# A change to a kernel

A Trainium2 kernel in raw Bass. Each change is traced through the code before it is run; then its result is given, and at the end why.

## The inputs

From the reference program:

~~~python
D_MODEL = 1024
BATCH = 1
SEQ = 1024
DEPTH = 2
DEC_BATCH = 8
DEC_SEQ = 4
PAST_LEN = 4096
PAGE_SIZE = 128
EPS = 1e-6
POOL_GROUPS = 4
POOL_GC = 64
POOL_W = POOL_GROUPS * POOL_GC
POOL_WINDOWS = (2, 4, 8, 16)
POOL_BUF = 15
MLA_H = 8
Q_LORA = 256
KV_LORA = 128
NOPE = 64
ROPE_DIM = 32
V_DIM = 64
MLA_W = MLA_H * V_DIM
ROPE_BASE = 10000.0
MLA_SCALE = (NOPE + ROPE_DIM) ** -0.5
Q_BLOCK = 128
GLA_H = 4
GLA_DK = 32
GLA_DV = 64
GLA_W = GLA_H * GLA_DV
GATE_RANK = 16
GATE_TAU = 16.0
GLA_CHUNK = 64
IN_WIDTHS = (POOL_W, Q_LORA, KV_LORA, ROPE_DIM, GLA_H * GLA_DK, GLA_H * GLA_DK, GLA_W, GATE_RANK, GLA_W)
IN_SPLITS = tuple(int(s) for s in np.cumsum(IN_WIDTHS)[:-1])
P_IN = sum(IN_WIDTHS)
MIX_W = POOL_W + MLA_W + GLA_W
N_MEM = 256
X_H = 4
X_HD = 128
X_W = X_H * X_HD
N_GROUPS = 4
EXP_PER_GROUP = 8
N_EXPERTS = N_GROUPS * EXP_PER_GROUP
TOP_K = 2
D_EXPERT = 256
MOE_BLOCK = 128
kernel_name = 'hybrid_pool_mla_gla_hiermoe_step'
~~~

The reference program's inputs, by name, type and shape:

~~~text
x_prompt: float32 [1, 1024, 1024]
x_sample: float32 [8, 4, 1024]
mem_prompt: float32 [1, 256, 1024]
cache_ckv: float32 [2, 320, 128, 128]
cache_kpe: float32 [2, 320, 128, 32]
page_table: int32 [8, 32]
state_pool: float32 [2, 8, 15, 256]
state_gla: float32 [2, 8, 4, 32, 64]
cache_mem_k: float32 [2, 8, 256, 4, 128]
cache_mem_v: float32 [2, 8, 256, 4, 128]
g_mix: float32 [2, 1024]
w_in: float32 [2, 1024, 1456]
w_pool: float32 [2, 4, 64, 64]
pool_scale: float32 [2, 256]
g_qn: float32 [2, 256]
w_uq: float32 [2, 256, 768]
g_kvn: float32 [2, 128]
w_uk: float32 [2, 128, 8, 64]
w_uv: float32 [2, 128, 8, 64]
w_gk2: float32 [2, 16, 128]
b_gk: float32 [2, 128]
g_gla: float32 [2, 64]
w_out: float32 [2, 1024, 1024]
g_x: float32 [2, 1024]
g_mem: float32 [2, 1024]
w_xq: float32 [2, 1024, 512]
w_xk: float32 [2, 1024, 512]
w_xv: float32 [2, 1024, 512]
w_xo: float32 [2, 512, 1024]
g_ffn: float32 [2, 1024]
w_rg: float32 [2, 1024, 4]
b_rg: float32 [2, 4]
w_re: float32 [2, 1024, 32]
b_re: float32 [2, 32]
w_eg: float32 [2, 32, 1024, 256]
w_eu: float32 [2, 32, 1024, 256]
w_ed: float32 [2, 32, 256, 1024]
g_final: float32 [1024]
~~~

## The kernel

This version passes the check below. Parts that the changes do not touch are left out, as marked.

~~~python
from contextlib import ExitStack
import numpy as np
import concourse.bass as bass
from concourse import mybir
F32 = mybir.dt.float32
I32 = mybir.dt.int32
U8 = mybir.dt.uint8
ALU = mybir.AluOpType
ACT = mybir.ActivationFunctionType
AX = mybir.AxisListType.X
P = 128
DEPTH, D, SEQ, DB, DT = 2, 1024, 1024, 8, 4
KT = D // P
ND = DB * DT
TOK = SEQ + ND
# ... lines 16 to 18 left out
EPS = 1e-6
H, NOPE, ROPE, VD = 8, 64, 32, 64
QK = NOPE + ROPE
MLA_SCALE = float(QK) ** -0.5
# ... lines 23 to 28 left out
PAST = PAGES * PAGE
KROW = 32
BLK = PAST // P
XH, XHD, NMEM = 4, 128, 256
X_SCALE = float(XHD) ** -0.5
NG, EPG, NE, DE = 4, 8, 32, 256
CAP = 128
OVER = 16
NBLK = NE + OVER
WE = KT * 2 * DE + DE // P * D
NR = NG + NE
# ... lines 40 to 46 stand in the diff
IN_MT, OUT_MT, XK_MT, XQ_MT, XO_MT = 8, 8, 4, 4, 8
RING = 4
RING_USES = IN_MT + OUT_MT + XK_MT + XQ_MT + XO_MT // 2
_c = {}
# ... lines 51 to 57 stand in the diff
_v = {}
_at = 0
for _n, _w in (("g_mix", 8), ("g_x", 8), ("g_ffn", 8), ("g_mem", 8), ("g_qn", 2), ("g_kvn", 1), ("b_gk", 1),
# ... lines 61 to 64 left out
def constants():
    c = np.zeros((P, NCONST), np.float32)
    def put(name, a):
        at, w = _c[name]
        c[:, at:at + w] = np.asarray(a, np.float32).reshape(-1, w) if np.ndim(a) == 2 else a
    i = np.arange(P)
    put("ident", np.eye(P))
    put("ones", 1.0)
    put("causal", np.where(i[None, :] <= i[:, None], 0.0, NEG))
# ... lines 74 to 83 stand in the diff
    put("colbatch", np.broadcast_to(col.reshape(1, -1), (P, DB * ND)))
    w = np.array([[WINDOWS[2 * k + p // 64] for k in range(2)] for p in range(P)], np.float32)
    put("pool_inv", 1.0 / w)
    n = np.arange(1, 17, dtype=np.float32)[None, None, :]
    put("pool_fix", (w[:, :, None] / np.minimum(n, w[:, :, None])).reshape(P, -1))
    put("iota32", np.broadcast_to(np.arange(NE)[None, :] - NE, (P, NE)))
# ... lines 90 to 95 stand in the diff
    ang = (pos[None, :] * inv[:, None].astype(np.float32)).astype(np.float32)
    cos, sin = np.cos(ang), np.sin(ang)
    rope = np.stack([np.concatenate([cos, cos]), np.concatenate([-sin, sin])], 1).astype(np.float32)
    s, t = np.arange(P)[:, None], np.arange(P)[None, :]
    masks = [((s // (2 * z) == t // (2 * z)) & (s % (2 * z) < z) & (t % (2 * z) >= z)) for z in LEVELS]
    return c, rope, np.stack(masks, 1).astype(np.float32)
def build(nc, ins, outs):
    with ExitStack() as ctx:
# ... lines 104 to 106 left out
        def sem(name):
            s = ctx.enter_context(nc.semaphore(name))
            sems.append(s)
            return s
# ... lines 111 to 116 left out
        W = KT * TOK
        pages, page_i, page_f = sb("pages", [P, DB], I32), sb("page_i", [P, DB], I32), sb("page_f", [P, DB])
        nmax = sb("nmax", [P, 2, 2])
# ... lines 120 to 123 left out
        ps = ctx.enter_context(nc.psum_tensor("ps", [P, 8, 512], F32))
        def view(at, *shape):
            n = int(np.prod(shape))
            v = arena[:, at:at + n]
            names = [f"a{k}" for k in range(len(shape))]
            if len(shape) == 1:
                return v
            return v.rearrange(f"p ({' '.join(names)}) -> p {' '.join(names)}",
                               **{n_: s for n_, s in zip(names[1:], shape[1:])})
        MIX, XN, PR, VG = 0, W, 2 * W, 3 * W
        SC = 3 * W + (NT + 1) * 512
        def con(name, rows=P):
            at, w = _c[name]
            return consts[0:rows, at:at + w]
# ... lines 138 to 140 left out
        ident, ones = con("ident"), con("ones")
        mix = view(MIX, KT, TOK)
# ... lines 143 to 153 left out
        dsum = view(MIX + 7 * TOK + 304, 2, 2, DB, POOL_BUF + DT)
        wpool = view(SC, 2, P)
        wgk = view(MIX + 4928, P)
        q_h = view(XN, 2, TOK)
# ... lines 158 to 164 stand in the diff
        qswap = view(S2, TOK)
        pt = view(S2 + TOK, 2, 512)
        w_h = view(S2 + TOK + 1024, 2, 384)
# ... lines 168 to 171 left out
        ckv_new, kr_new, ckv_tok = view(keep, ND), view(keep + 32, ND), view(keep + 64, P)
# ... lines 173 to 185 left out
        g_eb, g_ek = ([view(S2 + at + k, P) for at in (256, 2336)] for k in (0, P))
        g_qe, g_kt, g_ktt = view(S2 + 512, 2, P), view(S2 + 768, 2, P), view(S2 + 1024, 2, P)
        g_o, g_sq, g_tmp = view(S2 + 1280, 2, GW), view(S2 + 1792, GW), view(S2 + 2048, GW)
        g_last, g_ms = view(S2 + 2304, 2, DB), view(S2 + 2320, 2, GH)
# ... lines 190 to 199 stand in the diff
        mem_r, mv = view(SC + 6144, NMEM), view(MIX + 7 * TOK, 2, 512)
        qt, xon = view(XN, 2, XH, P), view(XN + 1024, 2, XH, XHD)
        kd, vd = view(XN + 2048, 2, XH, NMEM), view(XN + 4096, 2, 2, 512)
        d_qm = view(XN + 6144, XH, DB, ND)
# ... lines 204 to 211 left out
        e_all, oh1, oh2, both, r_tmp, rank = (view(R + 324 + 288 * k, NT + 1, NE) for k in range(6))
# ... lines 213 to 236 left out
        act_step, dve_step, pool_step = sem("act_step"), sem("dve_step"), sem("pool_step")
# ... lines 238 to 252 left out
        at_done, at_free, g_spread = sem("at_done"), sem("at_free"), sem("g_spread")
        kt_done, kt_evac, st_done, st_ready = sem("kt_done"), sem("kt_evac"), sem("st_done"), sem("st_ready")
# ... lines 255 to 263 stand in the diff
        mstd_ready, mnorm_ready, mv_done, mv_evac = sem("mstd_ready"), sem("mnorm_ready"), sem("mv_done"), sem("mv_evac")
        qt_ready = sem("qt_ready")
# ... lines 266 to 285 left out
            def mark(self, ins):
                self.n += 1
                return ins.then_inc(self.sem, 1)
            def sync(self):
                self.eng.wait_ge(self.sem, self.n)
# ... lines 291 to 430 left out
        def _(pe):
            pe.wait_ge(setup, 80)
            with pe.Fori(0, DEPTH) as l:
# ... lines 434 to 509 left out
                def proj(q, k, b):
                    bank = 4 + b
# ... lines 512 to 545 left out
                with pe.Fori(0, H // 2) as i:
                    for p in range(2):
# ... lines 548 to 563 left out
                        def values(qb, used):
                            for g, s in enumerate(used):
                                pe.wait_ge(tp_free[s % 2], n9 + s // 2 + 1)
                                for kb in range(4 * g, min(4 * g + 4, qb + 1)):
                                    if qb % 4 == 0 and kb == 0:
                                        pe.wait_ge(y_free, 4 * i + 2 * p + qb // 4 + 1)
                                    mm = pe.matmul(ps[:, 6 + qb // 4, (qb % 4) * P:(qb % 4 + 1) * P], v_h[:, p, kb, :],
                                                   pt[:, s % 2, (kb - 4 * g) * P:(kb - 4 * g + 1) * P],
                                                   start=kb == 0, stop=kb == qb)
                            if qb % 4 == 3:
                                mm.then_inc(y_done, 1)
# ... lines 575 to 594 left out
                pe.sem_inc(at_done, 1)
                pe.sem_inc(o_done, 1)
                def levels(p, first, w, idx):
                    for j, lv in enumerate(idx):
                        pe.wait_ge(at_free, first + j + 1)
# ... lines 600 to 603 left out
                def tile(i, p):
# ... lines 605 to 614 left out
                    pe.transpose(ps[:, 7, 0:P], g_kt[:, p, :], ident).then_inc(kt_done, 1)
# ... lines 616 to 637 left out
                pe.transpose(ps[0:ND, 7, 0:P], g_kt[:, 0, 0:ND], ident).then_inc(kt_done, 1)
# ... lines 639 to 653 left out
                pe.wait_ge(o_norm, NT + 2)
                pe.wait_ge(ot_evac, NT + 2)
                for k in range(2):
# ... lines 657 to 724 stand in the diff
                stage_end(pe, 4)
                linear(1, IN_MT, 2, mix)
# ... lines 727 to 916 left out
        def _(act):
            step = Steps(act, act_step)
            act.wait_ge(setup, 80)
            with act.Fori(0, DEPTH) as l:
# ... lines 921 to 927 left out
                def roots(src, r, width, count, base, ready, done):
                    for c in range(count):
                        act.wait_ge(ready, base + c + 1)
                        act.activation(r[:, c * width:(c + 1) * width], src[:, c, 0:width], ACT.Sqrt,
                                       bias=EPS).then_inc(done, 1)
# ... lines 933 to 947 left out
                act.activation(rstd[:, 1, :].rearrange("p (c n) -> p c n", c=NCH), ps[:, NCH:2 * NCH, 0:CH], ACT.Sqrt,
                               bias=EPS).then_inc(lat_std, 1)
# ... lines 950 to 952 left out
                for t in range(NT + 1):
# ... lines 954 to 959 left out
                    if t == 2:
                        act.wait_ge(z_done, 1)
                        act.wait_ge(kr_ready, 1)
                        act.activation(la.rearrange("p (c n) -> p c n", c=NCH), ps[:, 0:NCH, 0:CH], ACT.Identity,
                                       bias=gain("b_gk")).then_inc(z_evac, 1)
# ... lines 965 to 1016 left out
                act.wait_ge(w_full[0], 16 * (H // 2 + 1))
                act.wait_ge(w_full[1], 16 * (H // 2 + 1))
                act.sem_inc(o_evac, 2)
                act.sem_inc(ot_evac, 1)
                def exps(n, p, w, lv):
# ... lines 1022 to 1026 left out
                    if w == P:
                        step.mark(act.activation(g_ek[p], g_b[:, p, :], ACT.Exp, scale=-1.0, bias=g_b[:, p, P - 1:P]))
                        act.activation(g_last[:, p, 0:1], g_b[:, p, P - 1:P], ACT.Exp).then_inc(g_exp, 1)
                    else:
                        step.mark(act.activation(g_ek[0][:, 0:w], g_ek[0][:, 0:w], ACT.Exp))
                        act.activation(g_last[:, 0, :], g_b[:, 0, 0:ND].rearrange("p (b t) -> p b t", b=DB)[:, :, DT - 1], ACT.Exp).then_inc(g_exp, 1)
                def take_kt(n, p, w):
                    act.wait_ge(kt_done, n)
                    act.activation(g_ktt[0:w, p, :], ps[0:w, 7, 0:P], ACT.Copy).then_inc(kt_evac, 1)
                def take_o(n, p, w):
                    act.wait_ge(o_done, n + 1)
                    act.activation(g_o[0:w, p, :], ps[0:w, 4 + p, 0:GW], ACT.Copy).then_inc(o_evac, 1)
                    act.wait_ge(o_sum, n)
                    act.activation(g_ms[0:w, 1, :], g_ms[0:w, 0, :], ACT.Sqrt, bias=EPS, scale=1.0 / GV).then_inc(o_root, 1)
                def take_ot(n, w, cols):
                    act.wait_ge(ot_done, n)
                    act.activation(mix[:, 6:8, cols], ps[:, 6, 0:2 * w].rearrange("p (k t) -> p k t", k=2), ACT.Copy,
                                   scale=gain("g_gla")).then_inc(ot_evac, 1)
# ... lines 1045 to 1048 left out
                act.activation(g_last[:, 0, 0:1], g_b[:, 0, P - 1:P], ACT.Exp).then_inc(g_exp, 1)
# ... lines 1050 to 1067 left out
                for h in range(GH):
                    rows, cols = slice(GK * h, GK * (h + 1)), slice(GV * h, GV * (h + 1))
                    act.dma_start(outs["gla_p"][bass.ds(l, 1), h].rearrange("a k v -> (a k) v"), state[rows, cols]).then_inc(states_stored, 16)
                    act.dma_start(outs["gla_s"][bass.ds(l, 1), :, h].rearrange("a b k v -> (a k) b v"), d_state[rows, :, cols]).then_inc(states_stored, 16)
                act.wait_ge(states_stored, 16 * (DB + 4 + 2 * GH))
# ... lines 1073 to 1093 stand in the diff
                stage_end(act, 4)
                act.wait_ge(mem_full, 16)
                act.activation(mem_sq, mem, ACT.Square, scale=D ** -0.5).then_inc(msq_ready, 1)
                for k in range(KT):
                    if k == RING:
                        act.wait_ge(mssq_ready, 1)
                        act.activation(mem_r, ps[:, 6, 0:NMEM], ACT.Sqrt, bias=EPS).then_inc(mstd_ready, 1)
# ... lines 1101 to 1103 left out
                for j in range(XK_MT):
                    act.wait_ge(lin_done, IN_MT + OUT_MT + j + 1)
                    act.activation(mk[:, j, :], ps[:, (j % 2) * NCH, 0:NMEM], ACT.Copy).then_inc(lin_evac, 1)
                for t in range(2):
                    act.wait_ge(mv_done, t + 1)
                    act.activation(mv[:, t, :], ps[:, 6 + t, :], ACT.Copy).then_inc(mv_evac, 1)
# ... lines 1110 to 1114 left out
                def x_exps(n, p, w):
                    act.wait_ge(xm_ready, n)
                    for h in range(XH):
                        last = act.activation(px[0:w, p, h, :], ps[0:w, 2 * p + h // 2, (h % 2) * NMEM:(h % 2 + 1) * NMEM], ACT.Exp,
                                              bias=xm[0:w, p, 4 + h:5 + h], scale=X_SCALE, accum_out=xm[0:w, p, 8 + h:9 + h])
                    last.then_inc(xp_ready, 1)
                def keep_pt(n, p):
                    for g in range(2):
                        act.wait_ge(xt_done, 2 * n + g + 1)
                        act.activation(pxt[:, p, g, :], ps[:, 4 + g, :], ACT.Copy).then_inc(xt_evac, 1)
# ... lines 1125 to 1140 left out
                for c, tok in chunks:
                    act.wait_ge(lg_done, c + 1)
                    act.activation(lgt[0:NR, tok], ps[0:NR, c, 0:CH], ACT.Identity, bias=gain("b_r", 0, NR)).then_inc(lg_evac, 1)
                def keep_rows(t):
# ... lines 1145 to 1149 left out
                    act.activation(xr[0:m, t % 4, :].rearrange("p (a n) -> p a n", a=2), ps[0:m, b:b + 2, :], ACT.Copy).then_inc(xr_evac, 1)
# ... lines 1151 to 1153 left out
                act.activation(r_exp, r_exp, ACT.Exp).then_inc(rx_out, 1)
# ... lines 1155 to 1157 left out
                def gate_exp(n):
                    act.wait_ge(gu_done, n + 1)
                    act.activation(h_e, ps[:, 2, 0:DE], ACT.Exp, scale=-1.0).then_inc(ge_ready, 1)
                def keep_h(n, p):
                    act.wait_ge(ht_done, n + 1)
                    act.activation(h_t[:, p].rearrange("p k t -> p (k t)"), ps[:, 6, 0:DE], ACT.Copy).then_inc(ht_evac, 1)
# ... lines 1164 to 1212 left out
        def _(dve):
# ... lines 1214 to 1217 left out
            with dve.Fori(0, DEPTH) as l:
# ... lines 1219 to 1274 left out
                dve.tensor_tensor(kr[64:96, :], kr[64:96, :], kswap[64:96, :], ALU.add).then_inc(kr_ready, 1)
                dve.wait_ge(lat_std, 1)
                step(dve.reciprocal(rstd[:, 0, :], rstd[:, 0, :]))
                dve.reciprocal(rstd[:, 1, :], rstd[:, 1, :]).then_inc(lat_norm, 1)
# ... lines 1279 to 1303 left out
                dve.sem_inc(y_free, 2)
# ... lines 1305 to 1307 left out
                def max_of(qb, item):
# ... lines 1309 to 1311 left out
                    dve.tensor_scalar(nmax[:, qb % 2, 1:2], nmax[:, qb % 2, 0:1], -MLA_SCALE, None, ALU.mult).then_inc(nmax_ready, 1)
                def piece(p, k, b, tp, h):
                    dve.wait_ge(tp_done, tp)
                    if k < 3:
                        tok = (slice(0, 512), slice(512, 1024), slice(SEQ, TOK))[k]
                        src, dst = ps[0:QK, 4 + b, 0:tok.stop - tok.start], q_h[0:QK, p, tok]
                        dve.tensor_copy(dst, src).then_inc(tp_free[b], 1)
                    elif k < 5:
                        tok = (slice(0, 512), slice(512, 1024))[k - 3]
# ... lines 1321 to 1327 stand in the diff
                    src = q_h[64:96, p, SEQ:TOK].rearrange("p (b t) -> p b t", b=DB)
                    for j in range(4):
                        step.mark(dve.tensor_copy(qpe_dec[32 * j:32 * j + 32, :, j, bass.ds(DT * h, DT)], src))
                    step.mark(dve.tensor_copy(qpe_new[64:96, :, bass.ds(DT * h, DT)], src))
# ... lines 1332 to 1380 left out
                def take_levels(n8, p, w, order):
                    for j, lv in enumerate(order):
                        dve.wait_ge(at_done, n8 + j + 1 + 1)
                        src = ps[0:w, j % 4, 0:GH * w].rearrange("p (h t) -> p h t", h=GH)
                        dst = g_att[0:w, p, :, 0:w]
# ... lines 1386 to 1391 left out
                def norm_o(n, p, w, gate):
                    dve.wait_ge(o_evac, n + 2)
                    step(dve.tensor_tensor(g_sq[0:w, :], g_o[0:w, p, :], g_o[0:w, p, :], ALU.mult))
                    dve.tensor_reduce(g_ms[0:w, 0, :], g_sq[0:w, :].rearrange("p (h v) -> p h v", h=GH), AX, ALU.add).then_inc(o_sum, 1)
# ... lines 1396 to 1413 left out
                with dve.Fori(0, NT // 2) as i:
                    for p in range(2):
# ... lines 1416 to 1420 left out
                        for j, lv in enumerate([NL - 1] + list(range(NL - 1))):
                            dve.wait_ge(at_done, taken + j + 1 + 1)
                            dve.sem_inc(turn, 1)
# ... lines 1424 to 1430 left out
                            dve.sem_inc(turn, 1)
# ... lines 1432 to 1437 left out
                        dve.scalar_tensor_tensor(out=state, in0=state, scalar=g_last[:, p, 0:1], in1=g_tmp,
                                                 op0=ALU.mult, op1=ALU.add).then_inc(st_ready, 1)
# ... lines 1440 to 1464 left out
                dve.tensor_tensor(d_kt[0:ND], g_ktt[0:ND, 0, :].unsqueeze(1).broadcast_to([ND, DB, P]),
                                  con("rowbatch", ND).unsqueeze(2).broadcast_to([ND, DB, P]), ALU.mult).then_inc(dkt_ready, 1)
                norm_o(NT + 1, 0, ND, vg[0:ND, NT, GW:512])
                for b in range(DB):
# ... lines 1469 to 1471 left out
                    dve.scalar_tensor_tensor(out=d_state[:, b, :], in0=d_state[:, b, :], scalar=g_last[:, 0, b:b + 1], in1=g_tmp,
                                             op0=ALU.mult, op1=ALU.add).then_inc(st_ready, 1)
# ... lines 1474 to 1533 stand in the diff
                def add_linear(tiles, first, at=0):
                    for j in range(tiles):
                        dve.wait_ge(lin_done, first + j + 1)
                        xs = x[:, at + j, :].rearrange("p (c n) -> p c n", c=NCH)
                        dve.tensor_tensor(xs, xs, ps[:, (j % 2) * NCH:(j % 2 + 1) * NCH, 0:CH], ALU.add).then_inc(lin_evac, 1)
# ... lines 1539 to 1563 left out
                def x_norm(n, p, w):
                    dve.wait_ge(xv_done, n)
                    step.sync()
                    dve.tensor_tensor(xon[0:w, p], ps[0:w, 6, :].rearrange("p (h v) -> p h v", h=XH),
                                      xm[0:w, p, 12:16].unsqueeze(2).broadcast_to([w, XH, XHD]), ALU.mult).then_inc(xon_ready, 1)
                def x_keep(n, w, dst):
                    dve.wait_ge(xot_done, n)
                    dve.tensor_copy(dst, ps[:, 7, 0:XH * w].rearrange("p (h t) -> p h t", h=XH)).then_inc(xot_evac, 1)
# ... lines 1572 to 1618 left out
                    step(dve.tensor_tensor(tmp, onehot, every(con("iota32")[:, 0:n]), ALU.mult))
# ... lines 1620 to 1653 left out
                step.mark(dve.tensor_scalar(base, con("iota32"), float(CAP), float(CAP * NE), ALU.mult, ALU.add))
                step(dve.tensor_tensor(jump, oend, nov, ALU.subtract))
                step(dve.tensor_tensor(jump, jump, con("iota32"), ALU.subtract))
# ... lines 1657 to 1727 left out
        def _(pool):
# ... lines 1729 to 1732 left out
            step(pool.tensor_tensor(page_f[:, :], page_f[:, :], con("pmod").broadcast_to([P, DB]), ALU.add))
# ... lines 1734 to 1736 left out
            pool.dma_start(slots.rearrange("(p n) (f c) -> p (n f) c", p=P, c=512),
                           zeros.unsqueeze(1).broadcast_to([P, NBLK * CAP // P * 2, 512])).then_inc(slots_clear, 16)
            with pool.Fori(0, DEPTH) as l:
# ... lines 1740 to 1746 left out
                def rope_q(p, n):
# ... lines 1748 to 1751 left out
                    pool.tensor_tensor(q_h[64:96, p, :], q_h[64:96, p, :], qswap[64:96, :], ALU.add).then_inc(q_rope, 1)
# ... lines 1753 to 1764 left out
                pool.sem_inc(g_pool, 1)
                scale_mask = con("headmask").unsqueeze(2).broadcast_to([P, GH, P])
                def prepare(n, p, cols):
                    q, k = pr[:, 6, cols], pr[:, 7, cols]
                    pool.tensor_tensor(g_q0[:, p], q.unsqueeze(1).broadcast_to([P, GH, P]), scale_mask, ALU.mult).then_inc(g_spread, 1)
# ... lines 1770 to 1789 left out
                pool.memset(d_state, 0.0).then_inc(ds_clear, 1)
                stage_end(pool, 3)
# ... lines 1792 to 1804 stand in the diff
                stage_end(pool, 5)
                stage_end(pool, 6)
# ... lines 1807 to 1818 left out
                pool.sem_inc(qt_ready, 1)
# ... lines 1820 to 1832 left out
                pool.sem_inc(rows_ready, 1)
# ... lines 1834 to 1848 left out
def layout(i):
# ... lines 1850 to 1881 left out
    def put(name, a):
        at, n = _v[name]
        a = np.broadcast_to(a.reshape(-1, a.shape[-1]), (L, a.shape[-1]))
        v[:, :, at:at + n] = a.reshape(L, n, P).transpose(0, 2, 1)
# ... lines 1886 to 1925 left out
    return tuple(np.ascontiguousarray(a) for a in got)
~~~

## The check

Each version is built for the chip and then run in the instruction-level simulator with its race detector on. The run must end, and the outputs must be finite and agree with the reference within bounds. A version can fail by a data race, a semaphore race, a deadlock, NaN or inf, wrong values, a read of memory that it has not written, or a refusal by the build. The simulator fills memory that was never written with NaN and refuses most reads of bytes that still belong to an earlier tile. The race detector takes semaphore waits and drains, with what follows from them, as order. Queue order serves between TensorE's matmuls and transposes, except in the row-tile case below; on another engine it does not order a compute instruction's write after an earlier compute instruction's read, whatever the distance. It also counts as data races, when nothing orders them, two engines on one PSUM bank and 32-partition quadrant, reads included; two matmuls from different row tiles of one tiling mode into one bank and quadrant; and two Pool instructions in which different Q7 cores both read or both write the same 16 partitions, the cores being counted from each operand's start partition. A wait on an engine's compute instruction covers its earlier compute instructions. Most reads of SBUF or PSUM bytes last written under another tensor's name are refused, padding included.

## Change 1, to the kernel above

~~~diff
--- before.py
+++ after.py
@@ -40,7 +40,7 @@
 NEG = -1e30
 SCRATCH = 6640
 DSPLIT = 5
-NSLOT, NGR = 4, BLK // 4
+NSLOT = 3
 NPHYS = 320
 NXQ = (NT + 1) * P
 LOG_SCALE = float(np.log(GK ** -0.5))
@@ -51,7 +51,7 @@
 _at = 0
 for _n, _w in (("ident", 128), ("ones", 128), ("causal", 128), ("below", 128), ("headmask", GH), ("bdmask", GW),
                ("newmask", DB * ND), ("rowbatch", DB), ("colbatch", DB * ND), ("pool_inv", 2), ("pool_fix", 32),
-               ("iota32", 32), ("steps128", 8), ("pmod", 1), ("over", OVER)):
+               ("iota32", 32), ("steps128", 8), ("pmod", 1), ("over", OVER), ("sel", ND)):
     _c[_n] = (_at, _w)
     _at += _w
 NCONST = _at
@@ -74,10 +74,10 @@
     put("below", (i[:, None] < i[None, :]).astype(np.float32))
     put("headmask", (i[:, None] // GK == np.arange(GH)[None, :]) * np.float32(GK ** -0.5))
     put("bdmask", (i[:, None] // GK == np.arange(GW)[None, :] // GV).astype(np.float32))
-    key = np.arange(P)[:, None, None]
+    key = np.arange(ND)[None, None, :]
     b = np.arange(DB)[None, :, None]
-    t = (np.arange(ND) % DT)[None, None, :]
-    ok = (key // DT == b) & (key % DT <= t) & (key < ND)
+    t = (np.arange(P) % DT)[:, None, None]
+    ok = (key // DT == b) & (key % DT <= t)
     put("newmask", np.where(ok, 0.0, NEG).reshape(P, -1))
     put("rowbatch", (i[:, None] // DT == np.arange(DB)[None, :]).astype(np.float32))
     col = (np.arange(ND)[None, :] // DT == np.arange(DB)[:, None]).astype(np.float32)
@@ -90,6 +90,7 @@
     put("steps128", np.broadcast_to(128.0 * np.arange(1, 9)[None, :], (P, 8)))
     put("pmod", (i % (P // PAGES))[:, None])
     put("over", np.broadcast_to(np.arange(OVER)[None, :], (P, OVER)))
+    put("sel", (i[:, None] % ND == np.arange(ND)[None, :]).astype(np.float32))
     pos = np.concatenate([np.arange(SEQ), PAST + np.arange(ND) % DT]).astype(np.float32)
     half = ROPE // 2
     inv = np.float32(10000.0) ** (-np.arange(half, dtype=np.float32) * np.float32(2.0) / np.float32(ROPE))
@@ -158,7 +159,7 @@
         k_h = view(XN + 2 * TOK, 2, TOK)
         v_h = view(XN + 4 * TOK, 2, NT, P)
         prob = view(XN + 4 * TOK + 2048, 2, SEQ)
-        q_dec = view(SC, DB, 224)
+        q_dec = view(SC, DB, ND)
         qpe_dec = view(SC + 1792, DB, 4, ND)
         qpe_new = view(SC + 2816, DB, ND)
         S2 = SC + 3072
@@ -190,10 +191,16 @@
         d_state, d_qe, d_kt = view(XN + 3584, DB, GW), view(XN + 5632, DB, ND), view(XN + 5888, DB, P)
         ck = [view(XN + j * 5120, BLK, P) for j in range(NSLOT)]
         kr_c = [view(XN + j * 5120 + 4096, BLK, ROPE) for j in range(NSLOT)]
-        ct, k4 = view(S2, 2, 512), view(S2 + 1024, 2, P)
-        pd = view(S2 + 1280, BLK, ND)
-        mx, diag, mb, sm, p_new = (view(S2 + 2304 + 32 * k, ND) for k in range(5))
-        small, d_o, o_lat = nmax[:, 0, :], view(S2 + 2464, P), view(S2 + 2592, H, DB, DT)
+        HB = BLK // 2
+        ct, k4 = view(XN + NSLOT * 5120, 2, HB, P), view(XN + NSLOT * 5120 + 4096, 2, 512)
+        pd, pdt = view(XN + NSLOT * 5120 + 5120, 2 * 512), view(S2, 2, 512)
+        o_part, o_lat = view(S2 + 1024, DB, P), view(S2 + 2048, H, DB, DT)
+        p_new, w_sel = view(S2 + 2304, DB, ND), view(S2 + 2560, DB, ND)
+        ckv_rep, pn_t, pn_w = view(SC + 256, 4, ND), view(SC + 384, 2, ND), view(SC + 448, DB, ND)
+        m_all, l_all, m_neg = (view(SC + 704 + DB * k, DB) for k in range(3))
+        m_new, l_new = view(SC + 728, DB), view(SC + 736, DB)
+        st_t, st_d, st_e = view(SC + 744, 2, 5, ND), view(SC + 1064, 5, ND), view(SC + 1224, 5, ND)
+        st_m, st_r = view(SC + 1384, ND), view(SC + 1416, ND)
         mem, mem_n, mem_sq = view(VG, KT, NMEM), view(VG + 2048, KT, NMEM), view(SC + 4096, KT, NMEM)
         wxv = view(SC, KT, 512)
         xq, mk = view(MIX, XH, TOK), view(MIX + XH * NXQ, XH, NMEM)
@@ -255,9 +262,9 @@
         o_done, o_evac, o_sum, o_root, o_norm = sem("o_done"), sem("o_evac"), sem("o_sum"), sem("o_root"), sem("o_norm")
         ot_done, ot_evac, ds_full = sem("ot_done"), sem("ot_evac"), sem("ds_full")
         ds_clear, dkt_ready = sem("ds_clear"), sem("dkt_ready")
-        tok_done, tok_evac = sem("tok_done"), sem("tok_evac")
-        ct_done, ct_evac, k4_done, k4_evac = sem("ct_done"), sem("ct_evac"), sem("k4_done"), sem("k4_evac")
-        sc_done, shifted, pd_ready = sem("sc_done"), sem("shifted"), sem("pd_ready")
+        turned, k4_done, k4_evac = sem("turned"), sem("k4_done"), sem("k4_evac")
+        turn_free = [sem("turn_free_act"), sem("turn_free_dve")]
+        sc_done, m_ready, pd_ready, pv_done, o_kept = sem("sc_done"), sem("m_ready"), sem("pd_ready"), sem("pv_done"), sem("o_kept")
         tail_pe, tail_dve = sem("tail_pe"), sem("tail_dve")
         ck_full = [sem(f"ck_full{j}") for j in range(NSLOT)]
         mem_full, wxv_full, msq_ready, mssq_ready = sem("mem_full"), sem("wxv_full"), sem("msq_ready"), sem("mssq_ready")
@@ -657,68 +664,109 @@
                     mm = pe.transpose(ps[:, 6, k * ND:(k + 1) * ND], g_o[0:ND, 0, k * P:(k + 1) * P], ident[0:ND, 0:ND])
                 mm.then_inc(ot_done, 1)
                 stage_end(pe, 3)
-                pe.transpose(ps[0:ND, 3, 0:P], ckv_new, ident).then_inc(tok_done, 1)
-                pe.wait_ge(tok_evac, 1)
-                def turn_over(n, g):
+                pe.wait_ge(tail_dve, 1)
+                pe.transpose(ps[:, 3, 0:P], ckv_rep.rearrange("p r k -> p (r k)"), ident).then_inc(tail_pe, 1)
+                for n in range(DB):
+                    out = ps[0:ND, 3, P + n * ND:P + (n + 1) * ND]
+                    pe.matmul(out, q_dec[:, n, :], ckv_new, start=True, stop=False)
+                    mm = pe.matmul(out, qpe_new[64:96, n, :], kr_new[64:96, :], start=False, stop=True)
+                mm.then_inc(tail_pe, 1)
+                def ring_turns(u, blocks):
+                    if u >= 2:
+                        pe.wait_ge(turn_free[u % 2], u // 2)
+                    for j, b in enumerate(blocks):
+                        mm = pe.transpose(ps[:, u % 2, j * P:(j + 1) * P], b, ident)
+                    mm.then_inc(turned, 1)
+                def turn_half(n, h, u):
                     s = n % NSLOT
-                    if g == 0:
-                        pe.wait_ge(ck_full[s], 32 * (n // NSLOT + 1))
-                    pe.wait_ge(ct_evac, NGR * n + g + 1)
+                    for g in range(4):
+                        ring_turns(u + g, [ck[s][:, HB * h + 4 * g + j, :] for j in range(4)])
+                    if 2 * n + h >= 1:
+                        pe.wait_ge(k4_evac, 2 * n + h)
+                    for g in range(4):
+                        mm = pe.transpose(ps[:, 2, g * P:(g + 1) * P],
+                                          kr_c[s][:, HB * h + 4 * g:HB * h + 4 * g + 4, :].rearrange("p j r -> p (j r)"), ident)
+                    mm.then_inc(k4_done, 1)
+                def turn_probs(n, u):
+                    pe.wait_ge(pd_ready, n + 2)
+                    for g in range(2):
+                        ring_turns(u + g, [pd[:, (4 * g + j) * P:(4 * g + j + 1) * P] for j in range(4)])
+                def latent_scores(n, h, first):
+                    bank = 4 + 2 * (n % 2) + h
                     for j in range(4):
-                        mm = pe.transpose(ps[:, g % 2, j * P:(j + 1) * P], ck[s][:, 4 * g + j, :], ident)
-                    mm.then_inc(ct_done, 1)
-                    pe.wait_ge(k4_evac, NGR * n + g + 1)
-                    pe.transpose(ps[:, 2, 0:P], kr_c[s][:, 4 * g:4 * g + 4, :].rearrange("p j r -> p (j r)"), ident).then_inc(k4_done, 1)
-                def block_scores(n, g):
-                    out = ps[:, 4 + 2 * (n % 2) + g // 4, (g % 4) * P:(g % 4 + 1) * P]
-                    pe.wait_ge(ct_evac, NGR * n + g + 3)
-                    pe.wait_ge(k4_evac, NGR * n + g + 2)
-                    pe.matmul(out, k4[:, g % 2, :], qpe_dec[:, n, :, :].rearrange("p j q -> p (j q)"), start=True, stop=False)
-                    for j in range(4):
-                        mm = pe.matmul(out, ct[:, g % 2, j * P:(j + 1) * P], q_dec[:, n, 96 - ND * j:224 - ND * j],
-                                       start=False, stop=j == 3)
-                    mm.then_inc(sc_done, 1)
-                def new_scores(n):
-                    if n:
-                        pe.wait_ge(tail_dve, 5 * n)
-                    pe.matmul(ps[0:ND, 3, 0:ND], ckv_new, q_dec[:, n, 96:128], start=True, stop=False)
-                    pe.matmul(ps[0:ND, 3, 0:ND], kr_new[64:96, :], qpe_new[64:96, n, :], start=False, stop=True).then_inc(tail_pe, 1)
-                def max_rows(n):
-                    pe.wait_ge(tail_dve, 5 * n + 1)
-                    pe.transpose(ps[0:ND, 3, 0:P], mx, ident).then_inc(tail_pe, 1)
-                def max_everywhere(n):
-                    pe.wait_ge(tail_dve, 5 * n + 2)
-                    pe.matmul(ps[:, 3, 0:ND], ones[0:ND, :], diag[0:ND, :], start=True, stop=True).then_inc(tail_pe, 1)
-                def latents(n):
-                    pe.wait_ge(tail_dve, 5 * n + 3)
-                    for j in range(BLK):
-                        pe.matmul(ps[0:ND, 3, 0:P], pd[:, j, :], ck[n % NSLOT][:, j, :], start=j == 0, stop=False)
-                    pe.matmul(ps[0:ND, 3, 0:P], p_new[0:ND, :], ckv_tok[0:ND, :], start=False, stop=True)
-                    pe.matmul(ps[0:ND, 3, P:P + 1], sm, ones[:, 0:1], start=True, stop=True).then_inc(tail_pe, 1)
-                def latents_back(n):
-                    pe.wait_ge(tail_dve, 5 * n + 4)
-                    pe.transpose(ps[:, 3, 0:ND], d_o[0:ND, :], ident[0:ND, 0:ND]).then_inc(tail_pe, 1)
+                        mm = pe.matmul(ps[ND * j:ND * (j + 1), bank, :].rearrange("p (g k) -> p g k", g=4), q_dec[:, n, :],
+                                       ct[:, h].rearrange("p (g j) k -> p g j k", j=4)[:, :, j, :],
+                                       start=first, stop=not first, skip_group_check=True)
+                    return mm
+                def rope_scores(n, h, first):
+                    return pe.matmul(ps[:, 4 + 2 * (n % 2) + h, :], qpe_dec[:, n, :, :].rearrange("p j q -> p (j q)"), k4[:, h, :],
+                                     start=first, stop=not first, skip_group_check=True)
+                def half_ready(n, h, u):
+                    pe.wait_ge(turn_free[0], (u + 4) // 2)
+                    pe.wait_ge(turn_free[1], (u + 4) // 2)
+                    pe.wait_ge(k4_evac, 2 * n + h + 1)
+                def values(n, u):
+                    pe.wait_ge(turn_free[0], (u + 2) // 2)
+                    pe.wait_ge(turn_free[1], (u + 2) // 2)
+                    if n >= 4:
+                        pe.wait_ge(o_kept, n - 3)
+                    for g in range(8):
+                        for j in range(4):
+                            mm = pe.matmul(ps[ND * j:ND * (j + 1), 3, (n % 4) * P:(n % 4 + 1) * P],
+                                           pdt[:, g // 4, (g % 4) * P + ND * j:(g % 4) * P + ND * (j + 1)],
+                                           ck[n % NSLOT][:, 4 * g + j, :], start=g == 0, stop=g == 7, skip_group_check=True)
+                    mm.then_inc(pv_done, 1)
+                u = 0
                 for n in range(DB):
-                    turn_over(n, 0)
-                    for g in range(NGR):
-                        if g + 1 < NGR:
-                            turn_over(n, g + 1)
-                        block_scores(n, g)
-                        if n >= 1:
-                            if g == 0:
-                                max_rows(n - 1)
-                            if g == 1:
-                                max_everywhere(n - 1)
-                            if g == 3:
-                                latents(n - 1)
-                            if g == 5:
-                                latents_back(n - 1)
-                    new_scores(n)
-                for f in (max_rows, max_everywhere, latents, latents_back):
-                    f(DB - 1)
-                pe.wait_ge(tail_dve, 5 * DB)
+                    pe.wait_ge(ck_full[n % NSLOT], 32 * (n // NSLOT + 1))
+                    u0 = u
+                    turn_half(n, 0, u0)
+                    u = u0 + 4
+                    if n >= 1:
+                        up = u
+                        turn_probs(n - 1, up)
+                        u += 2
+                    u1 = u
+                    turn_half(n, 1, u1)
+                    u = u1 + 4
+                    half_ready(n, 0, u0)
+                    rope_scores(n, 0, True)
+                    latent_scores(n, 0, False)
+                    if n == 1:
+                        pe.wait_ge(tail_dve, 3)
+                    if n >= 1:
+                        values(n - 1, up)
+                    half_ready(n, 1, u1)
+                    latent_scores(n, 1, True)
+                    rope_scores(n, 1, False).then_inc(sc_done, 1)
+                pe.wait_ge(pd_ready, DB + 1)
+                pe.wait_ge(tail_dve, 4)
+                pe.wait_ge(k4_evac, 2 * DB)
+                pe.transpose(ps[0:DB, 2, 0:P], m_all, ident)
+                pe.transpose(ps[0:DB, 2, P:P + ND], m_new[0:ND, :], ident[0:ND, 0:ND])
+                pe.transpose(ps[0:DB, 2, 160:160 + P], l_all, ident)
+                pe.transpose(ps[0:DB, 2, 160 + P:320], l_new[0:ND, :], ident[0:ND, 0:ND]).then_inc(tail_pe, 1)
+                turn_probs(DB - 1, u)
+                values(DB - 1, u)
+                pe.wait_ge(tail_dve, 6)
+                pe.transpose(ps[:, 2, 0:DB], st_e[0:DB, 0:4, :].rearrange("p j q -> p (j q)"), ident[0:DB, 0:DB])
+                pe.transpose(ps[0:ND, 2, DB:2 * DB], st_e[0:DB, 4, :], ident[0:DB, 0:DB]).then_inc(tail_pe, 1)
+                pe.wait_ge(tail_dve, 7)
+                for g in range(2):
+                    mm = pe.transpose(ps[:, 2, 64 + g * ND:64 + (g + 1) * ND], pn_w[0:ND, 4 * g:4 * g + 4, :].rearrange("p b k -> p (b k)"),
+                                      ident[0:ND, 0:ND])
+                mm.then_inc(tail_pe, 1)
+                pe.wait_ge(tail_dve, 8)
+                pe.wait_ge(o_kept, DB)
+                for n in range(DB):
+                    r = slice(ND * (n % 4), ND * (n % 4) + ND)
+                    out = ps[:, 4, n * ND:(n + 1) * ND]
+                    pe.matmul(out, o_part[:, n, :], w_sel[:, n, :], start=True, stop=False)
+                    mm = pe.matmul(out, ckv_tok[r, :], pn_t[r, n // 4, :], start=False, stop=True)
+                mm.then_inc(tail_pe, 1)
+                pe.wait_ge(tail_dve, 9)
                 for h in range(H):
-                    mm = pe.matmul(ps[64 * (h % 2):64 * (h % 2) + 64, 0, (h // 2) * ND:(h // 2 + 1) * ND],
+                    mm = pe.matmul(ps[64 * (h % 2):64 * (h % 2) + 64, 5, (h // 2) * ND:(h // 2 + 1) * ND],
                                    wuv[:, h * VD:(h + 1) * VD], o_lat[:, h].rearrange("p b t -> p (b t)"),
                                    start=True, stop=True, skip_group_check=True)
                 mm.then_inc(tail_pe, 1)
@@ -1073,21 +1121,34 @@
                 step.sync()
                 step.restart()
                 stage_end(act, 3)
-                act.sem_inc(ct_evac, 2)
-                for n in range(DB + 1):
-                    for g in range(NGR if n < DB else 0):
-                        act.wait_ge(ct_done, NGR * n + g + 1)
-                        act.activation(ct[:, g % 2, :], ps[:, g % 2, :], ACT.Copy).then_inc(ct_evac, 1)
-                        if n >= 1 and g == 3:
-                            act.wait_ge(shifted, n)
-                            step.mark(act.activation(pd, pd, ACT.Exp, scale=MLA_SCALE))
-                            act.activation(p_new[0:ND, :], p_new[0:ND, :], ACT.Exp, scale=MLA_SCALE).then_inc(pd_ready, 1)
-                    if n == DB:
-                        act.wait_ge(shifted, n)
-                        step.mark(act.activation(pd, pd, ACT.Exp, scale=MLA_SCALE))
-                        act.activation(p_new[0:ND, :], p_new[0:ND, :], ACT.Exp, scale=MLA_SCALE).then_inc(pd_ready, 1)
-                act.wait_ge(tail_pe, 5 * DB + 1)
-                act.activation(mix[:, 2:6, SEQ:TOK], ps[:, 0, 0:4 * ND].rearrange("p (k t) -> p k t", k=4), ACT.Copy).then_inc(act_step, 1)
+                def take_turn(u, dst):
+                    act.wait_ge(turned, u + 1)
+                    act.activation(dst, ps[:, 0, :], ACT.Copy).then_inc(turn_free[0], 1)
+                def probs(n):
+                    act.wait_ge(m_ready, n + 1)
+                    act.activation(pd, ps[:, 4 + 2 * (n % 2):6 + 2 * (n % 2), :].rearrange("p a n -> p (a n)"), ACT.Exp,
+                                   bias=m_neg[:, n:n + 1], scale=MLA_SCALE, accum_out=l_all[:, n:n + 1]).then_inc(pd_ready, 1)
+                act.wait_ge(tail_dve, 3)
+                act.activation(p_new[0:ND], p_new[0:ND], ACT.Exp, scale=MLA_SCALE).then_inc(pd_ready, 1)
+                u = 0
+                for n in range(DB):
+                    for h in range(2):
+                        take_turn(u, ct[:, h, 0:4, :].rearrange("p b k -> p (b k)"))
+                        if h == 0 and n >= 1:
+                            probs(n - 1)
+                        take_turn(u + 2, ct[:, h, 8:12, :].rearrange("p b k -> p (b k)"))
+                        u += 4
+                        if h == 0 and n >= 1:
+                            take_turn(u, pdt[:, 0, :])
+                            u += 2
+                    act.wait_ge(k4_done, 2 * n + 2)
+                    act.activation(k4[:, 1, :], ps[:, 2, :], ACT.Copy).then_inc(k4_evac, 1)
+                probs(DB - 1)
+                take_turn(u, pdt[:, 0, :])
+                act.wait_ge(tail_dve, 5)
+                act.activation(st_e[0:DB], st_d[0:DB], ACT.Exp, scale=MLA_SCALE).then_inc(pd_ready, 1)
+                act.wait_ge(tail_pe, 7)
+                act.activation(mix[:, 2:6, SEQ:TOK], ps[:, 5, 0:4 * ND].rearrange("p (k t) -> p k t", k=4), ACT.Copy).then_inc(act_step, 1)
                 step.n += 1
                 step.sync()
                 step.restart()
@@ -1321,7 +1382,7 @@
                         dve.tensor_copy(k_h[0:NOPE, p, tok], ps[0:NOPE, 4 + b, :]).then_inc(tp_free[b], 1)
                     else:
                         dve.wait_ge(zeroed, 1)
-                        dve.tensor_copy(q_dec[:, :, bass.ds(96 + DT * h, DT)],
+                        dve.tensor_copy(q_dec[:, :, bass.ds(DT * h, DT)],
                                         ps[:, 4 + b, 0:ND].rearrange("p (b t) -> p b t", b=DB)).then_inc(tp_free[b], 1)
                 def q_pe(p, n, h):
                     dve.wait_ge(q_rope, n)
@@ -1474,60 +1535,70 @@
                 step.sync()
                 step.restart()
                 stage_end(dve, 3)
-                dve.sem_inc(k4_evac, 1)
-                dve.wait_ge(tok_done, 1)
-                dve.tensor_copy(ckv_tok[0:ND, :], ps[0:ND, 3, 0:P]).then_inc(tok_evac, 1)
-                def take_k4(n, g):
-                    dve.wait_ge(k4_done, NGR * n + g + 1)
-                    dve.tensor_copy(k4[:, g % 2, :], ps[:, 2, 0:P]).then_inc(k4_evac, 1)
-                def blocks_of(n):
-                    return ps[:, 4 + 2 * (n % 2):6 + 2 * (n % 2), :].rearrange("p a n -> p (a n)").rearrange("p (j q) -> p q j", q=ND)
+                dve.tensor_copy(ckv_rep, ckv_new.unsqueeze(1).broadcast_to([P, 4, ND])).then_inc(tail_dve, 1)
+                dve.wait_ge(tail_pe, 1)
+                dve.tensor_copy(ckv_tok, ps[:, 3, 0:P]).then_inc(tail_dve, 1)
+                dve.wait_ge(tail_pe, 2)
+                step(dve.tensor_tensor(p_new[0:ND], ps[0:ND, 3, P:P + DB * ND].rearrange("p (b k) -> p b k", b=DB),
+                                       con("newmask", ND).rearrange("p (b k) -> p b k", b=DB), ALU.add))
+                step(dve.tensor_reduce(m_new[0:ND, :], p_new[0:ND], AX, ALU.max))
+                dve.tensor_tensor(p_new[0:ND], p_new[0:ND], m_new[0:ND, :].unsqueeze(2).broadcast_to([ND, DB, ND]),
+                                  ALU.subtract).then_inc(tail_dve, 1)
+                def take_turn(u, dst):
+                    dve.wait_ge(turned, u + 1)
+                    dve.tensor_copy(dst, ps[:, 1, :]).then_inc(turn_free[1], 1)
                 def maxima(n):
-                    dve.wait_ge(sc_done, NGR * (n + 1))
-                    dve.wait_ge(tail_pe, 5 * n + 1)
-                    step.mark(dve.tensor_tensor(p_new[0:ND, :], ps[0:ND, 3, 0:ND],
-                                                con("newmask", ND).rearrange("p (b q) -> p b q", b=DB)[:, n, :], ALU.add))
-                    step(dve.tensor_reduce(mx, blocks_of(n), AX, ALU.max))
-                    dve.tensor_tensor(mx[0:ND, :], mx[0:ND, :], p_new[0:ND, :], ALU.max).then_inc(tail_dve, 1)
-                def diagonal(n):
-                    dve.wait_ge(tail_pe, 5 * n + 2)
-                    step(dve.reduce_max(small[0:ND, 0:1], ps[0:ND, 3, 0:P], AX))
-                    dve.tensor_scalar(diag[0:ND, :], ident[0:ND, 0:ND], small[0:ND, 0:1], None, ALU.mult).then_inc(tail_dve, 1)
-                def shift(n):
-                    dve.wait_ge(tail_pe, 5 * n + 3)
-                    step(dve.tensor_copy(mb, ps[:, 3, 0:ND]))
-                    step.mark(dve.tensor_tensor(p_new[0:ND, :], p_new[0:ND, :], mb[0:ND, :], ALU.subtract))
-                    dve.tensor_tensor(pd.rearrange("p j q -> p q j"), blocks_of(n), mb.unsqueeze(2).broadcast_to([P, ND, BLK]),
-                                      ALU.subtract).then_inc(shifted, 1)
-                def sums(n):
-                    dve.wait_ge(pd_ready, n + 1)
-                    step(dve.tensor_reduce(sm, pd.rearrange("p j q -> p q j"), AX, ALU.add))
-                    dve.tensor_tensor(sm[0:ND, :], sm[0:ND, :], p_new[0:ND, :], ALU.add).then_inc(tail_dve, 1)
-                def normalise(n):
-                    dve.wait_ge(tail_pe, 5 * n + 4)
-                    step(dve.reciprocal(small[0:ND, 1:2], ps[0:ND, 3, P:P + 1]))
-                    dve.tensor_scalar(d_o[0:ND, :], ps[0:ND, 3, 0:P], small[0:ND, 1:2], None, ALU.mult).then_inc(tail_dve, 1)
-                def keep_latent(n):
-                    dve.wait_ge(tail_pe, 5 * n + 5)
-                    dve.tensor_copy(o_lat[:, :, n, :], ps[:, 3, 0:ND].rearrange("p (h t) -> p h t", h=H)).then_inc(tail_dve, 1)
-                    dve.wait_ge(tail_dve, 5 * n + 5)
+                    dve.wait_ge(sc_done, n + 1)
+                    step(dve.reduce_max(m_all[:, n:n + 1], ps[:, 4 + 2 * (n % 2):6 + 2 * (n % 2), :].rearrange("p a n -> p (a n)"), AX))
+                    dve.tensor_scalar(m_neg[:, n:n + 1], m_all[:, n:n + 1], -MLA_SCALE, None, ALU.mult).then_inc(m_ready, 1)
+                def keep_o(n):
+                    dve.wait_ge(pv_done, n + 1)
+                    dve.tensor_copy(o_part[:, n, :], ps[:, 3, (n % 4) * P:(n % 4 + 1) * P]).then_inc(o_kept, 1)
+                u = 0
                 for n in range(DB):
-                    for g in range(NGR):
-                        take_k4(n, g)
-                        if n >= 1:
-                            if g == 1:
-                                diagonal(n - 1)
-                            if g == 2:
-                                shift(n - 1)
-                            if g == 3:
-                                sums(n - 1)
-                            if g == 5:
-                                normalise(n - 1)
-                            if g == 6:
-                                keep_latent(n - 1)
-                    maxima(n)
-                for f in (diagonal, shift, sums, normalise, keep_latent):
-                    f(DB - 1)
+                    if n >= 1:
+                        maxima(n - 1)
+                    for h in range(2):
+                        take_turn(u + 1, ct[:, h, 4:8, :].rearrange("p b k -> p (b k)"))
+                        take_turn(u + 3, ct[:, h, 12:16, :].rearrange("p b k -> p (b k)"))
+                        u += 4
+                        if h == 0:
+                            dve.wait_ge(k4_done, 2 * n + 1)
+                            dve.tensor_copy(k4[:, 0, :], ps[:, 2, :]).then_inc(k4_evac, 1)
+                            if n >= 1:
+                                take_turn(u + 1, pdt[:, 1, :])
+                                u += 2
+                    if n >= 1:
+                        keep_o(n - 1)
+                dve.wait_ge(pd_ready, 1)
+                step.mark(dve.tensor_reduce(l_new[0:ND, :], p_new[0:ND], AX, ALU.add))
+                maxima(DB - 1)
+                step.sync()
+                dve.sem_inc(tail_dve, 1)
+                dve.wait_ge(tail_pe, 3)
+                step(dve.tensor_copy(st_t[0:DB].rearrange("p a j q -> p (a j q)"), ps[0:DB, 2, 0:320]))
+                step(dve.tensor_reduce(st_m[0:DB, :], st_t[0:DB, 0].rearrange("p j q -> p q j"), AX, ALU.max))
+                dve.tensor_tensor(st_d[0:DB], st_t[0:DB, 0], st_m[0:DB, :].unsqueeze(1).broadcast_to([DB, 5, ND]),
+                                  ALU.subtract).then_inc(tail_dve, 1)
+                take_turn(u + 1, pdt[:, 1, :])
+                dve.wait_ge(pd_ready, DB + 2)
+                step(dve.tensor_tensor(st_d[0:DB], st_e[0:DB], st_t[0:DB, 1], ALU.mult))
+                step(dve.tensor_reduce(st_r[0:DB, :], st_d[0:DB].rearrange("p j q -> p q j"), AX, ALU.add))
+                step(dve.reciprocal(st_r[0:DB, :], st_r[0:DB, :]))
+                dve.tensor_tensor(st_e[0:DB], st_e[0:DB], st_r[0:DB, :].unsqueeze(1).broadcast_to([DB, 5, ND]),
+                                  ALU.mult).then_inc(tail_dve, 1)
+                keep_o(DB - 1)
+                dve.wait_ge(tail_pe, 4)
+                step.mark(dve.tensor_tensor(w_sel, con("sel").unsqueeze(1).broadcast_to([P, DB, ND]),
+                                            ps[:, 2, 0:DB].unsqueeze(2).broadcast_to([P, DB, ND]), ALU.mult))
+                dve.tensor_tensor(pn_w[0:ND], p_new[0:ND], ps[0:ND, 2, DB:2 * DB].unsqueeze(2).broadcast_to([ND, DB, ND]),
+                                  ALU.mult).then_inc(tail_dve, 1)
+                dve.wait_ge(tail_pe, 5)
+                step.sync()
+                dve.tensor_copy(pn_t, ps[:, 2, 64:64 + 2 * ND].rearrange("p (g q) -> p g q", g=2)).then_inc(tail_dve, 1)
+                dve.wait_ge(tail_pe, 6)
+                dve.tensor_copy(o_lat, ps[:, 4, 0:DB * ND].rearrange("p (b h t) -> p h b t", b=DB, h=H)).then_inc(tail_dve, 1)
+                dve.wait_ge(tail_dve, 9)
                 step.sync()
                 step.restart()
                 stage_end(dve, 4)
@@ -1792,13 +1863,13 @@
                 step(pool.tensor_copy(page_i[:, :], page_f[:, :]))
                 for n in range(DB):
                     if n >= NSLOT:
-                        pool.wait_ge(tail_pe, 5 * (n - NSLOT) + 4)
+                        pool.wait_ge(pv_done, n - NSLOT + 1)
                     for dst, cache in ((ck[n % NSLOT], "cache_ckv"), (kr_c[n % NSLOT], "cache_kpe")):
                         pool.indirect_dma_start(dst.rearrange("p j c -> p (j c)"), None,
                                                 ins[cache].rearrange("l n (q k) c -> (l n q) (k c)", k=KROW),
                                                 bass.IndirectOffsetOnAxis(ap=page_i[:, n:n + 1], axis=0)).then_inc(ck_full[n % NSLOT], 16)
                 for j in range(NSLOT):
-                    pool.wait_ge(ck_full[j], 32 * (DB // NSLOT))
+                    pool.wait_ge(ck_full[j], 32 * ((DB - 1 - j) // NSLOT + 1))
                 step(pool.tensor_scalar(page_f[:, :], page_f[:, :], float(NPHYS * PAGE // KROW), None, ALU.add))
                 step.restart()
                 stage_end(pool, 4)
~~~

### Trace

1. Hunks in order.
- `NSLOT` goes from 4 to 3; `NGR` is removed. New constant `sel` (width 32); `newmask` is transposed to query rows by key columns.
- `q_dec` shrinks to [DB, ND] at SC..SC+256; its DVE write moves to column `DT*h`.
- New views: `ct` (XN+15360, 4096 wide), `k4` (XN+19456, 1024), `pd` (XN+20480, 1024), `pdt`, `o_part`, `o_lat`, `p_new`, `w_sel` in S2, small buffers at SC+256..SC+1448.
- New semaphores: `turned`, `turn_free[0..1]`, `m_ready`, `pv_done`, `o_kept`.
- PE stage 4: banks 0/1 transposes, bank 2 rope keys and statistics, bank 3 new scores and values, banks 4-7 scores, banks 4 and 5 in the tail.
- ACT and DVE stage 4 are rewritten to match. Pool slot waits use `pv_done`.

2. Space. W = 8·1056 = 8448. `pd` ends at XN+21504 = 29952, below SC = 25344+4608 = 29952; it fits exactly. `w_sel` ends at S2+2816 = SC+5888, under SCRATCH 6640. `st_r` ends at SC+1448, below `qpe_dec` at SC+1792. `ckv_tok` is now written on 128 partitions with 128 columns.

3. Bank 3 at the start of stage 4. PE lines:
- `pe.wait_ge(tail_dve, 1)`, met by the DVE copy into `ckv_rep`.
- `pe.transpose(ps[:, 3, 0:P], ckv_rep..., ident).then_inc(tail_pe, 1)`, so tail_pe = 1.
- Then directly the loop `out = ps[0:ND, 3, P + n * ND:...]` with `pe.matmul(out, q_dec[:, n, :], ckv_new, start=True, ...)`, 16 matmuls, the last raising tail_pe to 2.

DVE lines:
- `dve.wait_ge(tail_pe, 1)`
- `dve.tensor_copy(ckv_tok, ps[:, 3, 0:P]).then_inc(tail_dve, 1)`, so tail_dve = 2.

Is the DVE read of bank 3 ordered against those matmuls? The read covers partitions 0-127, so it includes quadrant 0. The matmuls write partitions 0-31 of bank 3, columns 128..384. PE has no wait on tail_dve ≥ 2 between the transpose and the matmuls. DVE waits only for tail_pe ≥ 1, not 2. Both sides are released by the same event, completion of the transpose, and neither waits on the other. The Trainium skill, "PSUM — Partial Sum Buffer", states that two engines on one bank and quadrant collide even at disjoint columns, and the check counts this as a data race. The passing version had `pe.wait_ge(tok_evac, 1)` right after its transpose into bank 3; that wait was removed with nothing in its place. Finding: an unordered PE write and DVE read on bank 3, quadrant 0, on the first instructions of stage 4 in layer 0.

4. Row tiles in the same loop. The first matmul contracts 128 rows. The second takes `qpe_new[64:96]` and `kr_new[64:96]`, 32 rows at row 64, so a different tiling mode. The 32-row matmuls all use row tile 64, so no two row tiles of one mode meet here. In the tail, `ckv_tok[r, :]` and `pn_t[r, ...]` with r = 0, 32, 64, 96 write `ps[:, 4, n*ND:...]` on all partitions of bank 4. These are four row tiles of the 32-row mode in one bank and quadrant, with no semaphore between them, only 128-row matmuls interleaved. That is a second race by the check's rule, met later.

5. Transpose ring counts. n=0: u = 0..3 for half 0, 4..7 for half 1, u ends at 8. n=1: 8-11, probs 12-13, half 1 14-17. Each later n adds 10, so u = 78 after n=7, with the tail at 78 and 79. ACT takes the even u in the same sequence, DVE the odd. `turn_free[u%2] ≥ u//2` for u=2 needs one ACT copy (u=0); for u=3 it needs one DVE copy (u=1). Correct. `half_ready(0,0,0)` needs 2 on each, which covers u = 0..3. `values` at up=12 needs 7 on each, which covers u ≤ 13. The counts agree.

6. Deadlock at n=1? PE's `turn_probs(0)` waits pd_ready ≥ 2: the first increment comes from the `p_new` Exp, the second from `probs(0)`. That needs m_ready 1 from `maxima(0)`, which DVE issues first at n=1 after sc_done 1, raised at the end of n=0. ACT runs take(8), probs(0), take(10), take(12). PE's u=10 needs only take(8). The chain closes. PE's k4 transpose at (1,0) waits k4_evac ≥ 2, raised by ACT at the end of n=0 after k4_done 2. No cycle is found.

7. `k4_evac` has two incrementers, DVE for h=0 and ACT for h=1. Each increment follows a `k4_done` that PE raises only after waiting for the previous evac value, so the increments form a chain. The initial `sem_inc(k4_evac, 1)` is gone, and the thresholds `2n+h` and `2n+h+1` fit a start at 0.

8. Reuse of `ct` half 0 at n=1. ACT writes after turned ≥ 9, and that PE transpose follows the score matmuls of n=0, so the wait covers them. `pd` rewritten by probs(1) follows m_ready 2, then sc_done 2, which follows the transposes of `pd` at u=12 and 13. Ordered.

9. Bank 3 in the values loop. `values(0)` writes columns 0..128 after `tail_dve ≥ 3`, so the early DVE reads are done. `values(1)` at n=2 writes bank 3 while `keep_o(0)` reads it. PE's wait there is turn_free[1] ≥ 12 (u=23). DVE issues `keep_o(0)` at the end of n=1, before take(23), and a wait on a later instruction covers the earlier one. Ordered. In the tail, `values(7)` waits turn_free[1] ≥ 40 (u=79), which comes after `keep_o(6)`.

10. Score banks. probs(n-2) reads the banks reused by n. PE waited pd_ready ≥ n at `turn_probs(n-2)` in trip n-1, which covers it. `maxima` on DVE precedes probs through m_ready.

11. Pool. Slot n ≥ 3 waits `pv_done ≥ n-2`, the last PE use of that slot. Final waits are j=0: 96, j=1: 96, j=2: 64, matching n ∈ {0,3,6}, {1,4,7}, {2,5}. PE's `32*(n//3+1)` agrees.

12. Legality. Each DVE op has at most one PSUM tensor input. The `tensor_tensor` SBUF inputs all start at partition 0. The handling of column tile 96 and of `skip_group_check` in the builder is not printed. The semaphore count grows by one net; the reset code is left out.

13. Weighing. The bank 3 conflict of step 3 holds on every schedule because no wait links the two accesses, and it is the first new work of stage 4. The row-tile conflict in bank 4 (step 4) stands behind it. A build refusal over the new matmul shapes is possible but not shown by the printed lines. The forecast is a data race on PSUM bank 3, quadrant 0, between the `ckv_tok` copy and the new-score matmuls.

Verdict before the run: it fails with a data race (chance of passing: 4 in 100).

### Result

The version failed with a data race.

~~~text
PsumBankConflict: PSUM bank conflict (core 0): DVE READ(ps) and the earlier PE WRITE(ps) both use PSUM bank 3, partitions 0-31, and nothing orders them: the earlier instruction is PE instruction #1313 and engine DVE is only synchronized with PE instructions through #1304.
Prior Instruction I-1679 :  PE Matmult out=[dt.float32@ps_set+1792:[[4096, 32], [1, 32]]] in=[dt.float32@arena_set+36384:[[36592, 128], [1, 32]], dt.float32@arena_set+30080:[[36592, 128], [1, 32]]] start_tensor_calc=True stop_tensor_calc=False tile_size=(128, 32) tile_position=(0, 0) 
Current Instruction I-6368 : DVE TensorCopy wait:S[tail_pe]>=1 out=[dt.float32@arena_set+36448:[[36592, 128], [1, 128]]] in=[dt.float32@ps_set+1536:[[4096, 128], [1, 128]]]  update:S[tail_dve]++1
~~~

## Trying a fix

Step 3 found this fault. PE #1313, I-1679, is the n = 4 new-score matmul (ps 1792); DVE I-6368 is the `ckv_tok` copy (ps 1536). DVE is synchronised through PE #1304 only. PE must wait for `tail_dve` 2. Step 4's row tiles in bank 4 also need separate banks.

~~~diff
--- before.py
+++ after.py
@@ -667,4 +667,5 @@
                 pe.wait_ge(tail_dve, 1)
                 pe.transpose(ps[:, 3, 0:P], ckv_rep.rearrange("p r k -> p (r k)"), ident).then_inc(tail_pe, 1)
+                pe.wait_ge(tail_dve, 2)
                 for n in range(DB):
                     out = ps[0:ND, 3, P + n * ND:P + (n + 1) * ND]
@@ -761,5 +762,5 @@
                 for n in range(DB):
                     r = slice(ND * (n % 4), ND * (n % 4) + ND)
-                    out = ps[:, 4, n * ND:(n + 1) * ND]
+                    out = ps[:, 4 + n % 4, (n // 4) * ND:(n // 4 + 1) * ND]
                     pe.matmul(out, o_part[:, n, :], w_sel[:, n, :], start=True, stop=False)
                     mm = pe.matmul(out, ckv_tok[r, :], pn_t[r, n // 4, :], start=False, stop=True)
@@ -1598,5 +1599,6 @@
                 dve.tensor_copy(pn_t, ps[:, 2, 64:64 + 2 * ND].rearrange("p (g q) -> p g q", g=2)).then_inc(tail_dve, 1)
                 dve.wait_ge(tail_pe, 6)
-                dve.tensor_copy(o_lat, ps[:, 4, 0:DB * ND].rearrange("p (b h t) -> p h b t", b=DB, h=H)).then_inc(tail_dve, 1)
+                dve.tensor_copy(o_lat[:, :, 0:4, :], ps[:, 4:8, 0:ND].rearrange("p a (h t) -> p h a t", h=H))
+                dve.tensor_copy(o_lat[:, :, 4:8, :], ps[:, 4:8, ND:2 * ND].rearrange("p a (h t) -> p h a t", h=H)).then_inc(tail_dve, 1)
                 dve.wait_ge(tail_dve, 9)
                 step.sync()
~~~

The wait puts all 16 matmuls after the DVE copy, which itself needs only `tail_pe` 1, so no cycle arises and no count changes. Banks 4 to 7 are free after `pd_ready` 9; each then sees one 32-row tile. The split copy keeps the b order and raises `tail_dve` once, to 9. The rest of the rewritten stage has never run, so a hidden race or an unwritten byte remains the main risk. Chance of passing: 66 in 100.

The patched version passed the check.

The run bears out the added wait: the fault is cured, and the new stage passes to its end, though not run on a chip. It gives up the overlap of the `ckv_tok` copy with the 16 new-score matmuls. The split over banks 4 to 7 was not tested alone, so "also need separate banks" is not proven: no run shows whether the check refuses the four row tiles in one bank with 128-row matmuls between them.

## Why change 1 failed

The rule is in the message and in the Trainium skill, "PSUM — Partial Sum Buffer", which agree: two engines may not use one bank and quadrant unordered, even at disjoint columns. Before the change, `pe.wait_ge(tok_evac, 1)` after the transpose into bank 3 held every later matmul into that bank behind the DVE copy.

A chip would be harmed where the accesses overlap: the skill page reports status 1004 and wrong reads (not run here).

The trace in hindsight. Step 3 decided it, with the right pair, bank, quadrant and removed wait. It is wrong only at "Both sides are released by the same event": the DVE copy waits for the transpose to complete, while the matmuls wait for no semaphore and follow it in PE's queue.

Step 12 is false at "The semaphore count grows by one net". Six are added (`turned`, two `turn_free`, `m_ready`, `pv_done`, `o_kept`) and six go (`tok_done`, `tok_evac`, `ct_done`, `ct_evac`, `shifted`, one `ck_full` as `NSLOT` falls to 3), so the net is zero.

Step 2 rested on left-out values of `NT` and `keep`. The message confirms them: 30080 = 29952 + 4·32, and `ckv_tok` ends at 36576, within 36592.

The doubt about a build refusal in steps 12 and 13 is settled, since the kernel built. Whether the row tiles of step 4 are a second race for the check, as that step says, was not run.

To carry over. When a change places a second matmul group in a PSUM bank that another engine is about to evacuate, check that the group is ordered after that evacuation, or that evacuation after the group, or that the group uses another bank or other quadrants, since disjoint columns of one bank and quadrant do not separate the two. List each wait removed with the old block and find what replaces it.
